# A change to a kernel

A Trainium2 kernel in raw Bass for eight cores. Each change is traced through the code before it is run; then its result is given, and at the end why.

## The inputs

From the reference program:

~~~python
D_MODEL = 1024
BATCH = 8
SEQ = 2048
DEPTH = 1
GRID_W = 64
CTX_LEN = 256
CONV_W = 512
CONV_K = 3
N_HEADS = 8
N_KV_HEADS = 2
HEAD_DIM = 64
ATT_W = N_HEADS * HEAD_DIM
KV_W = N_KV_HEADS * HEAD_DIM
WINDOW = 128
BLOCK = 128
ROPE_BASE = 10000.0
N_GROUPS = 4
EXPERTS_PER_GROUP = 8
N_EXPERTS = N_GROUPS * EXPERTS_PER_GROUP
TOP_K = 2
EXPERT_FF = 256
N_MOD = 6
NORM_EPS = 1e-6
NEG_INF = -1e30
IN_SIZES = (CONV_W, CONV_W, CONV_W, ATT_W, KV_W, KV_W, D_MODEL, D_MODEL)
IN_COLS = sum(IN_SIZES)
KV_OFF = 3 * CONV_W + ATT_W
kernel_name = 'hybrid_shortconv_swa_hmoe_dit_block'
def setup_inputs(seed: int = 0) -> dict:
    key = jax.random.key(seed)
    ks = jax.random.split(key, 24)
    f32 = jnp.float32
    D = D_MODEL
    def nrm(k, shape, scale):
        return jax.random.normal(k, shape, f32) * scale
    return {
        'x': nrm(ks[0], (BATCH, SEQ, D), 1.0),
        'c': nrm(ks[1], (BATCH, D), 1.0),
        'ctx': nrm(ks[2], (BATCH, CTX_LEN, D), 1.0),
        'c_ctx': nrm(ks[3], (D,), 1.0),
        'w_ada': nrm(ks[4], (DEPTH, D, N_MOD * D), 0.5 * D ** -0.5),
        'b_ada': nrm(ks[5], (DEPTH, N_MOD * D), 0.02),
        'norm1_g': 1.0 + nrm(ks[6], (DEPTH, D), 0.01),
        'w_in': nrm(ks[7], (DEPTH, D, IN_COLS), D ** -0.5),
        'w_conv': nrm(ks[8], (DEPTH, CONV_K, CONV_W), CONV_K ** -0.5),
        'b_conv': nrm(ks[9], (DEPTH, CONV_W), 0.02),
        'w_a': nrm(ks[10], (DEPTH, CONV_W, D), CONV_W ** -0.5),
        'w_b': nrm(ks[11], (DEPTH, ATT_W, D), ATT_W ** -0.5),
        'sink': nrm(ks[12], (DEPTH, N_HEADS), 0.5),
        'w_o': nrm(ks[13], (DEPTH, D, D), D ** -0.5),
        'norm2_g': 1.0 + nrm(ks[14], (DEPTH, D), 0.01),
        'w_group': nrm(ks[15], (DEPTH, D, N_GROUPS), D ** -0.5),
        'b_group': nrm(ks[16], (DEPTH, N_GROUPS), 0.01),
        'w_router': nrm(ks[17], (DEPTH, D, N_EXPERTS), D ** -0.5),
        'b_router': nrm(ks[18], (DEPTH, N_EXPERTS), 0.01),
        'w_up': nrm(ks[19], (DEPTH, N_EXPERTS, D, 2 * EXPERT_FF), D ** -0.5),
        'w_down': nrm(ks[20], (DEPTH, N_EXPERTS, EXPERT_FF, D), EXPERT_FF ** -0.5),
        'final_g': 1.0 + nrm(ks[21], (D,), 0.01),
    }
~~~

## The kernel

This version passes the check below. Parts that the changes do not touch are left out, as marked.

~~~python
import math
from contextlib import ExitStack
import numpy as np
import concourse.bass as bass
import concourse.mybir as mybir
from concourse.bass_utils import run_bass_kernel_spmd
F32 = mybir.dt.float32
BF16 = mybir.dt.bfloat16
I32 = mybir.dt.int32
ALU = mybir.AluOpType
AF = mybir.ActivationFunctionType
AX = mybir.AxisListType
L = 2048
CTX = 256
D = 1024
NE = 32
BIG = 1.0e30
CAP = 256
NOV = 15
NST = 2
OOB = float(1 << 20)
NPC = 19
W_Q, W_CX0, W_CX1, W_B, W_GA0, W_GA1, W_GB0, W_GB1 = range(8)
RC_HP, RC_T32, RC_T4, RC_J, RC_E, RC_P, RC_ID, RC_N = 0, 30, 62, 66, 96, 128, 129, 161
class Sched:
    ENGS = ("pe", "act", "dve", "pool", "sp")
    PAGE = 64
    def __init__(self, nc, stack):
        self.nc = nc
        self.stack = stack
        self.ops = []
        self.wr = {}
        self.rd = {}
        self.esem = {e: stack.enter_context(nc.semaphore("sem_" + e)) for e in self.ENGS}
        self.dsems = {}
        self.seg = 0
        self.memo = {}
    def _dsem(self, key):
        if key not in self.dsems:
            self.dsems[key] = self.stack.enter_context(self.nc.semaphore("dsem_%d" % len(self.dsems)))
        return self.dsems[key]
    def cells(self, x):
# ... lines 43 to 45 left out
        row, npart = ap[0]
        es = 4 if x.dtype in (F32, I32) else 2
        off = x.offset
        p0 = off // row
# ... lines 50 to 53 left out
        runs = [(base, es)]
        for s, n in reversed(list(ap)[1:]):
            if s == 0 or n == 1:
                continue
            s = s * es
            if len(runs) == 1 and runs[0][1] == s:
                runs = [(runs[0][0], s * n)]
            else:
                runs = [(b + i * s, w) for i in range(n) for (b, w) in runs]
        pages = set()
        if x.tensor.name.startswith("ps"):
            runs = [(0, 1)]
        pg = self.PAGE if x.tensor.name == "s_B" else 4
# ... lines 67 to 71 left out
        return out
    def op(self, eng, fn, reads=(), writes=(), dma=None):
        oid = len(self.ops)
        deps = set()
        rc = set()
        for r in reads:
            rc.update(self.cells(r))
        wc = set()
        for w in writes:
            wc.update(self.cells(w))
        for c in rc:
            w = self.wr.get(c)
            if w is not None:
                deps.add(w)
            if c[0].startswith("ps"):
                deps.update(v for k, v in self.rd.get(c, {}).items() if k != eng)
        for c in wc:
            w = self.wr.get(c)
            if w is not None:
                deps.add(w)
            r = self.rd.get(c)
            if r:
                deps.update(r.values())
        tag = ("d", oid) if dma is not None else eng
        self.ops.append(dict(eng=eng, fn=fn, deps=deps, dma=dma, sig=False, seg=self.seg))
        for c in rc:
            if c not in wc:
                self.rd.setdefault(c, {})[tag] = oid
        for c in wc:
            self.wr[c] = oid
            self.rd[c] = {}
        return oid
    def emit(self, between):
# ... lines 105 to 151 left out
        def semof(k):
            return self.esem[k[1]] if k[0] == "e" else self._dsem(k[1])
# ... lines 154 to 156 left out
        for sg in range(nseg):
            with nc.Block() as block:
                for e in self.ENGS:
# ... lines 160 to 163 left out
                    def body(eng, lst=lst, fin=fin):
                        for waits, o in lst:
                            for k, v in waits:
                                eng.wait_ge(semof(k), v)
                            ins = o["fn"](eng)
                            if o["tick"] is not None:
                                k, v = o["tick"]
                                ins.then_inc(semof(k), 16 if k[0] == "d" else 1)
                        for k, v in fin:
                            eng.wait_ge(semof(k), v)
# ... lines 174 to 176 left out
def build_program():
    nc = bass.Bass("TRN2", target_bir_lowering=False)
    def DIN(n, s):
        return nc.dram_tensor(n, list(s), F32, kind="ExternalInput").ap()
# ... lines 181 to 183 left out
    wkv_d = DIN("wkv", [128, 8 * 384]); win_d = DIN("win", [8 * 128, 4096]); wc_d = DIN("wc", [128, 12]); bc_d = DIN("bc", [128, 4])
# ... lines 185 to 190 left out
    h2_d = nc.dram_tensor("h2_rows", [L, D], BF16).ap()
    wc16_d = nc.dram_tensor("w_cast", [NE * 384, 2080], BF16).ap()
    acc_d = nc.dram_tensor("acc_rows", [L, D], F32).ap()
    list_d = nc.dram_tensor("slot_list", [NE * L, 2], I32).ap()
    out_d = nc.dram_tensor("out", [L, D], F32, kind="ExternalOutput").ap()
    with ExitStack() as st:
        def SB(n, s, dt):
            return st.enter_context(nc.sbuf_tensor("s_" + n, list(s), dt))
        NBYTES = 203264
        BT = SB("B", [128, NBYTES // 2], BF16)
        def rg(off, n, dt=BF16):
            es = 2 if dt == BF16 else 4
            v = BT[:, off // 2:(off + n * es) // 2]
            return v if dt == BF16 else v.bitcast(dt)
# ... lines 205 to 207 left out
        HT = rg(O_HT, 8 * 2304).rearrange("p (k n) -> p k n", k=8)
        WSr = [rg(O_WS + i * 8192, 4096) for i in range(3)] + [rg(O_W3, 4096)]
# ... lines 210 to 215 left out
        xs8 = [rg(O_MT + i * 4096, 1024, F32) for i in range(8)] + [rg(O_QO + i * 4096, 1024, F32) for i in range(8)]
# ... lines 217 to 225 left out
        MD = rg(O_MD, 2048, F32)
        G1b = MD[:, 0:1024]; G2b = MD[:, 1024:2048]
        O_FR = O_MD + 8192
# ... lines 229 to 248 left out
        ps = [st.enter_context(nc.psum_tensor("ps%d" % i, [128, 512], F32)) for i in range(8)]
        psb = [p[:, :].bitcast(BF16) for p in ps]
        S = Sched(nc, st)
        _bnd = {}
        def bnd(v):
            if v not in _bnd:
                _bnd[v] = nc.gpsimd.to_reg(v)
            return _bnd[v]
        def aps(*xs):
            return [x for x in xs if x is not None and not isinstance(x, (int, float))]
        def TT(out, a, b, op, eng="dve", xr=()):
            S.op(eng, lambda e: e.tensor_tensor(out=out, in0=a, in1=b, op=op), aps(a, b) + list(xr), [out])
        def TS(out, a, s1, s2, op0, op1=None, eng="dve"):
            if op1 is None:
                S.op(eng, lambda e: e.tensor_scalar(out=out, in0=a, scalar1=s1, scalar2=None, op0=op0), aps(a, s1), [out])
            else:
                S.op(eng, lambda e: e.tensor_scalar(out=out, in0=a, scalar1=s1, scalar2=s2, op0=op0, op1=op1), aps(a, s1, s2), [out])
        def STT(out, a, s, b, op0, op1):
            S.op("dve", lambda e: e.scalar_tensor_tensor(out=out, in0=a, scalar=s, in1=b, op0=op0, op1=op1), aps(a, s, b), [out])
        def RED(out, a, op):
            S.op("dve", lambda e: e.tensor_reduce(out=out, in_=a, axis=AX.X, op=op), [a], [out])
        def CP(out, a, eng="dve"):
            S.op(eng, lambda e: e.tensor_copy(out=out, in_=a), [a], [out])
        def RCP(out, a):
            S.op("dve", lambda e: e.reciprocal(out=out, in_=a), [a], [out])
        def MS(out, v, eng="dve"):
            S.op(eng, lambda e: e.memset(out, v), [], [out])
        def ACT(out, a, func, scale=None, bias=None, accum=None):
            kw = {}
            if scale is not None:
                kw["scale"] = scale
            if bias is not None:
                kw["bias"] = bias
            if accum is not None:
                kw["accum_out"] = accum
            S.op("act", lambda e: e.activation(out=out, in_=a, func=func, **kw), aps(a, scale, bias), aps(out, accum))
        def MM(lst, xw=()):
            def fn(e):
                ins = None
                for (o, l, r, s0, s1) in lst:
                    ins = e.matmul(o, lhsT=l, rhs=r, start=s0, stop=s1)
                return ins
            S.op("pe", fn, [l for (_, l, _, _, _) in lst] + [r for (_, _, r, _, _) in lst], [o for (o, _, _, _, _) in lst] + list(xw))
        def TR(lst):
            def fn(e):
                ins = None
                for (o, i_) in lst:
                    ins = e.transpose(o, i_, identb[:])
                return ins
            S.op("pe", fn, [i_ for (_, i_) in lst] + [identb[:]], [o for (o, _) in lst])
        def gdma(out, in_, rd, wr, key):
            S.op("pool", lambda e: e.dma_start(out=out, in_=in_), rd, wr, dma=key)
        def sdma(out, in_, rd, wr, key):
            S.op("sp", lambda e: e.dma_start(out=out, in_=in_), rd, wr, dma=key)
        def expert_of(s):
            return (s % 4) * 8 + s // 4
        PRE = list(range(2, 10)) + list(range(11, 11 + 2 * (NPC - 8), 2))
        _pc = [0]
        def precast(n):
            for _ in range(n):
                if _pc[0] >= NPC:
                    return
                s = PRE[_pc[0]]
                _pc[0] += 1
                r0 = expert_of(s) * 128
                gdma(wc16_d[r0 * 3:r0 * 3 + 384, 0:2048], wmoe_d[r0:r0 + 128, :].rearrange("p (a n) -> (p a) n", a=3), [], [("pc", s)], ("pc", s % 4))
        def ws_load(i, src, n=4096):
            gdma(WSr[i][:, 0:n], src, [], [WSr[i][:, 0:n]], ("ws", i))
        def win_load(i, w):
            ws_load(i, win_d[w * 128:(w + 1) * 128, :])
        def w8(i):
            return WSr[i].rearrange("p (k n) -> p k n", n=512)
        sdma(ccs[:], cc_d, [], [ccs[:]], "c0")
        sdma(bad1[:], bada1_d, [], [bad1[:]], "c1")
        sdma(ng1s[:], ng1_d, [], [ng1s[:]], "c2")
        gdma(identb[:], id_d, [], [identb[:]], "c3")
        for n in range(3):
            ws_load(n, wada_d[n * 128:(n + 1) * 128, :])
        gdma(mslot, wada_d[3 * 128:4 * 128, :], [], [mslot], "ms")
        ws_load(3, wkv_d, 3072)
        sdma(bad2[:], bada2c_d, [], [bad2[:]], "c16")
        sdma(ng2s[:], ng2c_d, [], [ng2s[:]], "c17")
        sdma(wcs[:], wc_d, [], [wcs[:]], "c4")
        sdma(bcs[:], bc_d, [], [bcs[:]], "c5")
        sdma(esb[:], sink_d.rearrange("a b -> (a b)").partition_broadcast(128), [], [esb[:]], "c6")
        sdma(brtb[:], brt_d.partition_broadcast(128), [], [brtb[:]], "c7")
        sdma(rc[:], rc_d, [], [rc[:]], "c8")
        def x_load(t):
            src_d = x_d[t * 128:(t + 1) * 128, :] if t < 16 else ctx_d[(t - 16) * 128:(t - 15) * 128, :]
            sdma(xs8[t % 16], src_d, [], [xs8[t % 16]], ("xs", t % 16))
        for t in range(16):
            x_load(t)
# ... lines 341 to 351 left out
        psm = ps[7]
        mload = [WSr[0], WSr[1], WSr[2], mslot]
        def mod1_chunk(n):
            w = mload[n].rearrange("p (k n) -> p k n", n=512)
            lst = []
            for j in range(4):
                col = (n * 4 + j) * 2
                for k in range(8):
                    lst.append((psm[:, col:col + 2], w[:, k, j * 128:(j + 1) * 128], scb[:, k, :], k == 0, k == 7))
            MM(lst)
        ss = stat[:, 0:20]; rstd = stat[:, 20:40]; ss2 = stat[:, 40:56]; rstd2 = stat[:, 56:72]
        ss3 = stat[:, 72:88]; rstd3 = stat[:, 88:104]
        RD = 1.0 / math.sqrt(D)
        def rs_calc(dst, src):
            ACT(dst, src, AF.Sqrt, bias=stat[:, 105:106])
            RCP(dst, dst)
        GT = [list(range(g * 4, min(g * 4 + 4, 18))) for g in range(5)]
        GB = [(0, 1, 2, 3), (4, 5, 6, 0), (1, 2, 3, 4), (5, 6, 0, 1), (2, 3, 4, 5)]
        def s0_stats(g):
            tl = GT[g]
            for t in tl:
                ACT(junk, xs8[t % 16], AF.Square, scale=RD, accum=ss[:, t:t + 1])
            rs_calc(rstd[:, tl[0]:tl[-1] + 1], ss[:, tl[0]:tl[-1] + 1])
        def s0_tr(g):
            for i, t in enumerate(GT[g]):
                xn = xn4[t % 4]
                TS(xn, xs8[t % 16], rstd[:, t:t + 1], None, ALU.mult)
                if t + 16 < 18:
                    x_load(t + 16)
                TR([(psb[GB[g][k // 2]][:, (k % 2) * 512 + i * 128:(k % 2) * 512 + (i + 1) * 128], xn[:, k * 128:(k + 1) * 128]) for k in range(8)])
        def s0_ev(g):
            n = len(GT[g]) * 128
            c0 = GT[g][0] * 128
            c = 0 if g < 4 else 1
            for k in range(8):
                src = psb[GB[g][k // 2]][:, (k % 2) * 512:(k % 2) * 512 + n]
                dst = HT[:, k, c0:c0 + n]
                sc = A1[:, 2 * k + c:2 * k + c + 1]; bi = B1[:, 2 * k + c:2 * k + c + 1]
                if (k // 2) % 2 == 0:
                    ACT(dst, src, AF.Identity, scale=sc, bias=bi)
                else:
                    TS(dst, src, sc, bi, ALU.mult, ALU.add)
        def m2_load(n):
            gdma(mslot, wada_d[(4 + n) * 128:(5 + n) * 128, :], [], [mslot], "ms")
        def m2_chunk(n, bk):
            w = mslot.rearrange("p (k n) -> p k n", n=512)
            if 2 <= n < 6:
# ... lines 399 to 409 left out
            TT(dst, ps[bk][:], dst, ALU.add)
        def router_fold(bk):
            STT(A2[:], B2[:, 16:32], 1.0, ng2s[:], ALU.add, ALU.mult)
            CP(B2h[:, 0:16], B2[:, 0:16])
            TT(B2h[:, 16:32], B2[:, 0:16], B2h[:, 0:16], ALU.subtract)
            CP(wrtr, wrtf)
            for k in range(8):
                TS(wrt[:, k, :], wrtf[:, k, :], A2[:, 2 * k:2 * k + 1], None, ALU.mult)
            MM([(ps[bk][:, 0:36], B2h[:, h * 16 + 2 * k:h * 16 + 2 * k + 1].to_broadcast([128, 128]), wrtr[:, k, :], h == 0 and k == 0, h == 1 and k == 7)
                for h in range(2) for k in range(8)])
            TT(brtb[:], ps[bk][:, 0:36], brtb[:], ALU.add)
        def rope_unit(ui, wsl, wcol, c, dst, banks, half_bank=None):
            bA, bB = banks
            t0 = c * 512
            MM([(ps[bA][:], wsl[:, k, wcol:wcol + 128], HT[:, k, t0:t0 + 512], k == 0, k == 7) for k in range(8)])
            ACT(qraws[ui % 2], ps[bA][:], AF.Copy)
            return lambda: rope_fin(ui, c, dst, bA, bB)
        def rope_fin(ui, c, dst, bA, bB):
            t0 = c * 512
            MM([(ps[bB][:], pmb[:], qraws[ui % 2], True, True)])
            TT(tmpA[ui % 2], ps[bA][:], C2[:, t0:t0 + 512], ALU.mult)
            TT(tmpB[ui % 2], ps[bB][:], S2[:, t0:t0 + 512], ALU.mult)
            TT(dst, tmpA[ui % 2], tmpB[ui % 2], ALU.add)
        wkv = WSr[3][:, 0:3072].rearrange("p (k n) -> p k n", n=384)
        _pend = [None]
        _ui = [0]
        def rope_push(wsl, wcol, c, dst):
            ui = _ui[0]; _ui[0] += 1
            fin = rope_unit(ui, wsl, wcol, c, dst, ((0, 1), (2, 3), (4, 5))[ui % 3])
            if _pend[0] is not None:
                _pend[0]()
            _pend[0] = fin
        def rope_flush():
            if _pend[0] is not None:
                _pend[0]()
            _pend[0] = None
        def v_group(g, bk):
            lst = []
            for i, t in enumerate(GT[g]):
                for k in range(8):
                    lst.append((ps[bk][:, i * 128:(i + 1) * 128], HT[:, k, t * 128:(t + 1) * 128], wkv[:, k, 256:384], k == 0, k == 7))
            MM(lst)
            nt = len(GT[g])
            for kv in range(2):
                ACT(Vx5[:, g * 4:g * 4 + nt, 1 + 2 * kv, :],
                    ps[bk][:, 0:nt * 128].rearrange("p (t n) -> p t n", n=128)[:, :, kv * 64:(kv + 1) * 64], AF.Copy)
        for n in range(4):
            mod1_chunk(n)
        TT(B1[:], psm[:, 0:32], bad1[:], ALU.add)
        STT(A1[:], B1[:, 16:32], 1.0, ng1s[:], ALU.add, ALU.mult)
        gdma(pmb[:], pm_d, [], [pmb[:]], "c9")
        gdma(C2, c2_d, [], [C2], "c10")
        gdma(S2, s2_d, [], [S2], "c11")
        win_load(0, W_Q)
        win_load(1, W_CX0)
        s0_stats(0)
        s0_stats(1)
        s0_tr(0)
        sdma(MD, bada2_d.partition_broadcast(128), [], [MD], "c12")
        m2_load(0)
        gdma(m01[:], m01_d, [], [m01[:]], "c13")
        sdma(rg(O_FR, 288, F32), wrt_d, [], [wrtf], "c14")
        gdma(umb[:], um_d, [], [umb[:]], "c15")
        s0_ev(0)
        s0_tr(1)
# ... lines 475 to 481 left out
            sdma(list_d.rearrange("(q p n) o -> q p (n o)", p=128, q=2)[hf], fill, [fill], [("listfill", hf)], ("lf", hf))
        for c in range(4):
            for kvh in range(2):
                rope_push(wkv, kvh * 128, c, kT[:, kvh, c * 512:(c + 1) * 512])
        wq = w8(0)
        for kvh in range(2):
            bk = (6, 7)[kvh]
            MM([(ps[bk][:, 0:256], wkv[:, k, kvh * 128:(kvh + 1) * 128], HT[:, k, 2048:2304], k == 0, k == 7) for k in range(8)])
            ACT(kT[:, kvh, 2048:2304], ps[bk][:, 0:256], AF.Copy)
        for g in range(5):
            v_group(g, (6, 7)[g % 2])
        win_load(2, W_CX1)
        win_load(3, W_GA0)
        precast(3)
        for ci in range(4):
            for j in range(4):
                rope_push(wq, j * 128, ci, qT[:, j, ci * 512:(ci + 1) * 512])
            if ci % 2 == 0:
                m2_chunk(ci // 2, 6)
                m2_load(ci // 2 + 1)
                precast(1)
        rope_flush()
        win_load(0, W_B)
        MS(ucv[:, :, 0:1], 0.0)
        MS(ucv[:, :, 2049:2050], 0.0)
        _cb = [0]
        def cx_unit(j, c):
            w = w8(1 if j < 2 else 2)
            jj = j % 2
            bA, bB = ((0, 1), (2, 3), (4, 5))[_cb[0] % 3]
            u = _cb[0] % 2
            _cb[0] += 1
            MM([(ps[bA][:], w[:, k, (2 * jj) * 128:(2 * jj + 1) * 128], HT[:, k, c * 512:(c + 1) * 512], k == 0, k == 7) for k in range(8)])
            MM([(ps[bB][:], w[:, k, (2 * jj + 1) * 128:(2 * jj + 2) * 128], HT[:, k, c * 512:(c + 1) * 512], k == 0, k == 7) for k in range(8)])
            ACT(tmpA[u], ps[bA][:], AF.Copy)
            TT(ucv[:, j, 1 + c * 512:1 + (c + 1) * 512], ps[bB][:], tmpA[u], ALU.mult)
        def conv(j, c):
            o0 = c * 512
            dst = cv32(j, c)
            ACT(dst, ucv[:, j, o0:o0 + 512], AF.Identity, scale=wcs[:, j * 3:j * 3 + 1], bias=bcs[:, j:j + 1])
            STT(dst, ucv[:, j, o0 + 1:o0 + 513], wcs[:, j * 3 + 1:j * 3 + 2], dst, ALU.mult, ALU.add)
            STT(dst, ucv[:, j, o0 + 2:o0 + 514], wcs[:, j * 3 + 2:j * 3 + 3], dst, ALU.mult, ALU.add)
        def cv32(j, c):
            return rg(O_MT + (j * 4 + c) * 2048, 512, F32)
        _m2n = [2]
        for j in range(4):
            for c in range(4):
                cx_unit(j, c)
                if c >= 1:
                    conv(j, c - 1)
                if c == 3 or (j == 1 and c == 1):
                    n = _m2n[0]
                    _m2n[0] += 1
                    m2_chunk(n, 6)
                    m2_load(n + 1)
                    if n == 5:
                        router_fold(7)
            conv(j, 3)
            if j == 1:
                ws_load(1, wa_d)
            if j == 3:
                precast(1)
        for j in range(4):
            for c in range(4):
                bk = (j * 4 + c) % 6
                MM([(ps[bk][:], w8(0)[:, k, j * 128:(j + 1) * 128], HT[:, k, c * 512:(c + 1) * 512], k == 0, k == 7) for k in range(8)])
                TT(cvT[:, j, c * 512:(c + 1) * 512], ps[bk][:], cv32(j, c), ALU.mult)
            if j == 0:
                m2_chunk(7, 7)
            if j == 1:
                win_load(2, W_GA1)
                precast(1)
        ws_load(0, wb_d)
        S.op("act", lambda e: e.activation(out=esb[:], in_=esb[:], func=AF.Exp), [esb[:]], [esb[:]])
        def att_unit(n, kvh, pbi):
            kts = []
            if n > 0:
                kts.append(((n - 1) * 128, n - 1, 0))
            kts.append((n * 128, n, None))
            if n < 15:
                kts.append(((n + 1) * 128, n + 1, 1))
            kts.append((2048, 16, None)); kts.append((2176, 17, None))
            return dict(n=n, kvh=kvh, kts=kts, Pb=Pbs[pbi], i=pbi, qc0=n * 128)
        _sb = [0]
        def att_scores(u, p0):
            pr = u["kts"][p0:p0 + 2]
            if not pr:
                return
            kvh = u["kvh"]; qc0 = u["qc0"]; Pb = u["Pb"]
# ... lines 571 to 577 left out
            MM(lst)
            w = len(pr)
            for hh in range(2):
                ACT(Pb[:, p0:p0 + w, hh * 256:(hh + 1) * 256], ps[bks[hh]][:, 0:w * 256].rearrange("p (t n) -> p t n", n=256), AF.Exp, scale=0.125)
            for i, (kc, vt, mk) in enumerate(pr):
                if mk is not None:
                    v = Pb[:, p0 + i, :].rearrange("p (b n) -> p b n", n=128)
                    TT(v, v, m01[:, mk * 128:(mk + 1) * 128].unsqueeze(1).to_broadcast([128, 4, 128]), ALU.mult, eng="pool")
        def att_pv(u):
            kvh = u["kvh"]; kts = u["kts"]; Pb = u["Pb"]; qc0 = u["qc0"]
            bO = 4 + u["i"]
            nk = len(kts)
            lst = []
            for hh in range(2):
                v0 = (1 + 2 * kvh - hh) * 64
                for i, (kc, vt, mk) in enumerate(kts):
                    lst.append((ps[bO][:, hh * 256:(hh + 1) * 256], Vx[:, vt, v0:v0 + 128], Pb[:, i, hh * 256:(hh + 1) * 256], i == 0, i == nk - 1))
            MM(lst)
            dn = dnr[u["i"]]
            for hh in range(2):
                so = slice(64 * (1 - hh), 64 * (1 - hh) + 64); do_ = slice(64 * hh, 64 * hh + 64)
                TT(dn[do_, :].rearrange("p (j n) -> p j n", n=128), ps[bO][so, hh * 256:(hh + 1) * 256].rearrange("p (j n) -> p j n", n=128),
                   esb[so, kvh * 4 + hh * 2:kvh * 4 + hh * 2 + 2].unsqueeze(2).to_broadcast([64, 2, 128]), ALU.add)
            RCP(dn[:], dn[:])
            for hh in range(2):
                do_ = slice(64 * hh, 64 * hh + 64)
                TT(qT[do_, 2 * kvh:2 * kvh + 2, qc0:qc0 + 128], ps[bO][do_, hh * 256:(hh + 1) * 256].rearrange("p (j n) -> p j n", n=128),
                   dn[do_, :].rearrange("p (j n) -> p j n", n=128), ALU.mult)
        def gate_y(w, oc, c, bY, src):
            return [(ps[bY][:], w[:, k, oc * 128:(oc + 1) * 128], src[:, k, c * 512:(c + 1) * 512], k == 0, k == 3) for k in range(4)]
        def gate_g(w, oc, c, bG):
            return [(ps[bG][:], w[:, k, (oc % 4) * 128:(oc % 4 + 1) * 128], HT[:, k, c * 512:(c + 1) * 512], k == 0, k == 7) for k in range(8)]
        wa_v = WSr[1].rearrange("p (k n) -> p k n", n=1024)
        ga = [(oc, c) for oc in range(8) for c in range(4)]
        units = [att_unit(i // 2, i % 2, i % 2) for i in range(32)]
        for i in range(33):
            if i < 32:
# ... lines 615 to 617 left out
                yl = gate_y(wa_v, oc, c, 7, cvT)
                att_scores(u, 0)
                att_scores(u, 2)
                MM(gl)
                ACT(tmpA[i % 2], ps[6][:], AF.Tanh, scale=0.5)
                att_scores(u, 4)
                MM(yl)
                STT(mT[:, oc, c * 512:(c + 1) * 512], tmpA[i % 2], 1.0, ps[7][:], ALU.add, ALU.mult)
            if i >= 1:
                att_pv(units[i - 1])
            if i == 16:
                win_load(3, W_GB0)
            if i % 4 == 0 and i < 28:
                precast(1)
        win_load(1, W_GB1)
        O_XW = [O_WS + 16384, O_WS + 20480, O_FR, O_FR + 4096, O_KV + 32768, O_KV + 36864] + [O_KV + 12288 + i * 4096 for i in range(4)]
        NXS = len(O_XW)
        xw = [rg(o, 1024, F32) for o in O_XW]
        def xw_load(t):
            if t < 16:
                sdma(xw[t % NXS], x_d[t * 128:(t + 1) * 128, :], [], [xw[t % NXS]], ("xw", t % NXS))
        wos = rg(O_KV, 8192, F32)
        sdma(wos, wo_d, [], [wos], "wos")
        for t in range(6):
            xw_load(t)
        TS(G1b, G1b, 0.5, None, ALU.mult)
        wb_v = WSr[0].rearrange("p (k n) -> p k n", n=1024)
        gbw = [w8(3), w8(1)]
        def gb_unit(i):
            oc, c = i % 8, i // 8
            b0 = (2 * i) % 4
            MM(gate_g(gbw[oc // 4], oc, c, b0 + 1))
            MM(gate_y(wb_v, oc, c, b0, qT))
            ACT(tmpA[i % 2], ps[b0 + 1][:], AF.Tanh, scale=0.5)
            tb = qraws[i % 2]
            STT(tb, tmpA[i % 2], 1.0, ps[b0][:], ALU.add, ALU.mult)
            TT(mT[:, oc, c * 512:(c + 1) * 512], mT[:, oc, c * 512:(c + 1) * 512], tb, ALU.add)
        NH = 4
# ... lines 656 to 658 left out
        CHK = ((0, 6), (6, 6), (12, 4))
        _tm = [O_TM + 4096]
        def tf(n, dt=F32):
            o = _tm[0]
            _tm[0] += n * (2 if dt == BF16 else 4)
            assert _tm[0] <= O_MD
            return rg(o, n, dt)
        r_cnt = tf(32)
# ... lines 667 to 670 left out
        f_pf = tf(12)
        assert _tm[0] <= O_TM + 8192
        _tm[0] = O_TM + 6144
        oc_, cum, cut = tf(32), tf(32), tf(32)
        cmp_ = tf(480).rearrange("p (j n) -> p j n", n=32)
        ej, xj, cj, ok_ = tf(16)[:, 0:15], tf(16)[:, 0:15], tf(16)[:, 0:15], tf(16)[:, 0:15]
        tj, tv = tf(32)[:, 0:30], tf(48)[:, 0:45]
        cmw = rg(20480, 480, F32).rearrange("p (j n) -> p j n", n=32)
        def wo_mm(t):
            xb = xw[t % NXS]
            b0 = 4 if t < 12 else (0, 2, 4, 0)[t - 12]
            for h in range(2):
                bk = b0 + h
                MM([(ps[bk][:], mT[:, k, t * 128:(t + 1) * 128], wof[:, k, h * 512:(h + 1) * 512], k == 0, k == 7) for k in range(8)])
                TT(xb[:, h * 512:(h + 1) * 512], ps[bk][:], xb[:, h * 512:(h + 1) * 512], ALU.add)
            sdma(acc_d[t * 128:(t + 1) * 128, :], xb, [xb], [("acc", t)], ("acc", t % NXS))
        def wo_sq(t):
            ACT(hrow[t % NH], xw[t % NXS], AF.Square, scale=RD, accum=ss2[:, t:t + 1])
            rs_calc(rstd2[:, t:t + 1], ss2[:, t:t + 1])
        def wo_row(t):
            hr = hrow[t % NH]
            ACT(hr, xw[t % NXS], AF.Copy, scale=rstd2[:, t:t + 1])
            sdma(h2_d[t * 128:(t + 1) * 128, :], hr, [hr], [("h2d", t)], ("hrow", t % NH))
            xw_load(t + NXS)
        def n2_tr(t):
            TR([(psb[6][:, k * 128:(k + 1) * 128], hrow[t % NH][:, k * 128:(k + 1) * 128]) for k in range(8)])
            ACT(h2T[t % 2], psb[6].rearrange("p (k n) -> p k n", n=128), AF.Copy)
        def chunk_of(t):
            return min(t // 6, 2)
        def n2_router(t):
            bk = 7
            q = chunk_of(t)
            i = t - CHK[q][0]
            MM([(ps[bk][:, i * 36:(i + 1) * 36], h2T[t % 2][:, k, :], wrt[:, k, :], k == 0, k == 7) for k in range(8)])
            TT(lgb[q % 2][:, i, :], ps[bk][:, i * 36:(i + 1) * 36], brtb[:], ALU.add)
        lkeys = [("list", t, k) for t in range(16) for k in range(2)]
        def route(q):
            t0, n = CHK[q]
# ... lines 709 to 714 left out
            def bc(i, m):
                return sm[:, i, :].unsqueeze(2).to_broadcast([128, n, m])
            RED(sm[:, 0, :], lgg, ALU.max)
            TT(r_gsh, lgg, bc(0, 4), ALU.subtract)
            TT(r_gm, lgg, bc(0, 4), ALU.is_equal)
            TT(r_gm, r_gm, t4, ALU.mult)
            RED(sm[:, 1, :], r_gm, ALU.max)
            yield
            ACT(r_gsh, r_gsh, AF.Exp)
            TT(r_gm, r_gm, bc(1, 4), ALU.is_equal)
            TS(r_gm, r_gm, BIG, -BIG, ALU.mult, ALU.add)
            TT(r_ml.rearrange("p t (g n) -> p t g n", n=8), lge.rearrange("p t (g n) -> p t g n", n=8),
               r_gm.unsqueeze(3).to_broadcast([128, n, 4, 8]), ALU.add)
            RED(sm[:, 2, :], r_ml, ALU.max)
            yield
            def onehot(dst, src, mi):
                TT(dst, src, bc(mi, 32), ALU.is_equal)
                TT(dst, dst, t32, ALU.mult)
                RED(sm[:, 9, :], dst, ALU.max)
                TT(dst, dst, bc(9, 32), ALU.is_equal)
            onehot(r_k1, r_ml, 2)
            yield
            STT(r_ml, r_k1, -BIG, r_ml, ALU.mult, ALU.add)
            RED(sm[:, 3, :], r_ml, ALU.max)
            TT(sm[:, 5, :], sm[:, 3, :], sm[:, 2, :], ALU.subtract)
# ... lines 740 to 751 left out
            w = n * 32
            lst = [(ps[b][:, 224:224 + w], umb[:], r_mk, True, False)]
            for d in range(1, n):
                lst.append((ps[b][:, 224 + d * 32:224 + w], onesb[:], r_mk[:, 0:w - d * 32], False, d == n - 1))
            lst += [(ps[b][:, 416:448], onesb[:], r_mk[:, d * 32:(d + 1) * 32], d == 0, d == n - 1) for d in range(n)]
            MM(lst)
            yield
            pr = ps[b][:, 224:224 + w].rearrange("p (t n) -> p t n", n=32)
            if q == 0:
                CP(r_rb, pr)
                CP(r_cnt, ps[b][:, 416:448])
            else:
                TT(r_rb, pr, r_cnt.unsqueeze(1).to_broadcast([128, n, 32]), ALU.add)
                TT(r_cnt, ps[b][:, 416:448], r_cnt, ALU.add)
            STT(r_rb, r_rb, 32.0, rc[:, RC_E:RC_P].unsqueeze(1).to_broadcast([128, n, 32]), ALU.mult, ALU.add)
            yield
            for k, rk in enumerate((r_k1, r_k2)):
# ... lines 769 to 771 left out
                for i in range(n):
# ... lines 773 to 775 left out
                    S.op("pool", lambda e, pc=pc, pp=pp: e.indirect_dma_start(
                        out=list_d, out_offset=bass.IndirectOffsetOnAxis(ap=pc, axis=0), in_=pp, in_offset=None,
                        bounds_check=bnd(NE * L - 1), oob_is_err=False),
                        [pc, pp, ("listfill", 0), ("listfill", 1)], [("list", t, k)], dma=("disp", q))
                if k == 0:
                    yield
        O_WX = [40960, 61440, O_FR, 73728, 86016, 98304, 110592, 122880, 135168, 147456]
        NB = len(O_WX)
        wx = [rg(o, 6144) for o in O_WX]
        def wup_v(s):
            return wx[s][:, 0:4096].rearrange("p (k n) -> p k n", n=512)
        def wdn_v(s):
            return wx[s][:, 4096:6144].rearrange("p (f n) -> p f n", n=1024)
        NS = NE + NST
        def wload(s, xr=()):
            if s >= NS:
                return
            xr = list(xr)
            b = s % NB
            if s >= NE:
                c = (s - NE) * 3
                ix = ovt[:, c:c + 1]
                S.op("pool", lambda e: e.indirect_dma_start(
                    out=wx[b], out_offset=None, in_=wmoe_d, in_offset=bass.IndirectOffsetOnAxis(ap=ix, axis=0),
                    bounds_check=bnd(NE * 128 - 1), oob_is_err=False), [ix], [wx[b]], dma=("wx", b))
                return
            r0 = expert_of(s) * 128
            if s in PRE:
                sdma(wx[b].rearrange("p (a n) -> p a n", a=3), wc16_d[r0 * 3:r0 * 3 + 384, 0:2048].rearrange("(p a) n -> p a n", a=3),
                     [("pc", s)] + xr, [wx[b]], ("wxs", b))
            else:
                gdma(wx[b], wmoe_d[r0:r0 + 128, :], [], [wx[b]], ("wx", b))
        NG = 3
        xg = [[rg((2 * i + h) * 2048, 1024) for h in range(2)] for i in range(NG)]
        steps = {9: 0, 11: 1, 13: 2, 15: 3, 17: 4, 19: 5, 21: 6, 23: 7, 24: 8, 26: 9, 28: 10, 30: 11}
        todo_row, todo_rt, todo_sq, rt = [], [], [], []
        for i in range(32):
# ... lines 813 to 816 left out
            if i == 8:
                for t in range(6, NXS):
                    xw_load(t)
            if rt:
                next(rt[0], None)
# ... lines 822 to 841 left out
        for _ in rt[0]:
            pass
        for i in range(NG):
            for h in range(2):
                MS(xg[i][h], 0.0, "pool")
        wload(0)
        wload(1)
        r1 = route(1)
        wo_row(11)
# ... lines 851 to 871 left out
        next(r1)
        next(r1)
        n2_router(13)
        n2_tr(14)
        wo_row(15)
        n2_router(14)
        for _ in r1:
            pass
        n2_tr(15)
        n2_router(15)
        for _ in route(2):
            pass
        for s_ in range(2, NB):
            wload(s_)
        S.op("act", lambda e: e.dma_start(out=slst[:, :].rearrange("p (h e) -> p h e", h=2), in_=list_d[0:CAP * NE, :].rearrange("(h p e) o -> p h (e o)", h=2, p=128)), lkeys, [slst[:]], dma="lst")
        ACT(stat[:, 104:105], stat[:, 104:105], AF.Silu)
        jj15 = rc[:, RC_J:RC_E].rearrange("p (j h) -> p j h", h=2)[:, :, 0]
        hp15 = rc[:, RC_HP:RC_HP + 30].rearrange("p (j h) -> p j h", h=2)
        TS(oc_, r_cnt, float(CAP), None, ALU.is_gt)
        for c in range(2, 8):
            STT(oc_, r_cnt, float(CAP * c), oc_, ALU.is_gt, ALU.add)
        CP(cum, oc_)
        for d in (1, 2, 4, 8, 16):
            CP(cut, cum)
            TT(cum[:, d:32], cut[:, d:32], cut[:, 0:32 - d], ALU.add)
        CP(ovn[:], cum[:, 31:32])
# ... lines 898 to 904 left out
        TT(tj3, hp15, cj.unsqueeze(2).to_broadcast([128, 15, 2]), ALU.add)
        TS(tj, tj, float(NE), None, ALU.mult)
        TS(ok_, ej, float(NE), OOB, ALU.is_ge, ALU.mult)
        TT(ok_, ok_, ej, ALU.add)
        TT(tv3[:, :, 1:3], tj3, ok_.unsqueeze(2).to_broadcast([128, 15, 2]), ALU.add)
        TS(tv3[:, :, 0], ej, 128.0, rc[:, RC_P:RC_ID], ALU.mult, ALU.add)
        CP(ovt[:], tv)
        xgT = [rg(12288 + i * 4096, 2048).rearrange("p (k n) -> p k n", n=256) for i in range(2)]
        yb = [[rg(20480 + (2 * i + h) * 4096, 1024, F32) for h in range(2)] for i in range(2)]
        FG = rg(36864, 1024, F32)
        h2k = [("h2d", t) for t in range(16)]
        def idx_col(s, h):
            if s < NE:
                c = h * 64 + expert_of(s) * 2
                return slst[:, c:c + 1], slst[:, c + 1:c + 2].bitcast(F32)
            c = (s - NE) * 4 + h * 2
            return lov[:, c:c + 1], lov[:, c + 1:c + 2].bitcast(F32)
        def gather(s):
            if s >= NS:
                return
            i = s % NG
            for h in range(2):
                col, _ = idx_col(s, h)
                S.op("pool", lambda e, h=h, col=col: e.indirect_dma_start(
                    out=xg[i][h], out_offset=None, in_=h2_d, in_offset=bass.IndirectOffsetOnAxis(ap=col, axis=0),
                    bounds_check=bnd(L - 1), oob_is_err=False), [col] + h2k, [xg[i][h]], dma=("xg", i, h))
        def scatter(s):
            i = s % 2
            if s >= NE:
                before = [("accw", s - d, h) for d in range(1, 5) for h in range(2)]
            elif s >= 4:
                before = [("accw", s - 4, h) for h in range(2)]
            else:
                before = [("acc", t) for t in range(16)]
            for h in range(2):
                col, _ = idx_col(s, h)
                S.op("pool", lambda e, h=h, col=col: e.indirect_dma_start(
                    out=acc_d, out_offset=bass.IndirectOffsetOnAxis(ap=col, axis=0), in_=yb[i][h], in_offset=None,
                    bounds_check=bnd(L - 1), oob_is_err=False, compute_op=ALU.add), [col, yb[i][h]] + before, [("accw", s, h)], dma=("yb", i, h))
        TB = (0, 1); UB = (2, 3); DB = (4, 5, 6, 7)
        def st_T(s):
            i = s % 2
            for q in range(2):
                TR([(psb[TB[q]][:, (k % 4) * 256 + h * 128:(k % 4) * 256 + (h + 1) * 128], xg[s % NG][h][:, k * 128:(k + 1) * 128])
                    for k in range(4 * q, 4 * q + 4) for h in range(2)])
                for k in range(4 * q, 4 * q + 4):
                    src = psb[TB[q]][:, (k % 4) * 256:(k % 4 + 1) * 256]
                    if q == 0:
                        ACT(xgT[i][:, k, :], src, AF.Identity, scale=A2[:, 2 * k:2 * k + 1], bias=B2[:, 2 * k:2 * k + 1])
                    else:
                        TS(xgT[i][:, k, :], src, A2[:, 2 * k:2 * k + 1], B2[:, 2 * k:2 * k + 1], ALU.mult, ALU.add)
        def st_up(s):
            i = s % 2; b = s % NB
            for q in range(2):
                lst = []
                for j in range(2):
                    c0 = (2 * q + j) * 128
                    for k in range(8):
                        lst.append((ps[UB[q]][:, j * 256:(j + 1) * 256], wup_v(b)[:, k, c0:c0 + 128], xgT[i][:, k, :], k == 0, k == 7))
                MM(lst)
            ACT(sil[i], ps[UB[0]][:], AF.Silu)
            TT(actT[i][:, :, :].rearrange("p f n -> p (f n)"), ps[UB[1]][:], sil[i], ALU.mult)
        def st_down(s):
            i = s % 2; b = s % NB
            for h in range(2):
                for n in range(2):
                    bk = DB[2 * h + n]
                    MM([(ps[bk][:], actT[i][:, f, h * 128:(h + 1) * 128], wdn_v(b)[:, f, n * 512:(n + 1) * 512], f == 0, f == 1) for f in range(2)], [("pass", s)] if h == 1 and n == 1 else [])
                    STT(yb[i][h][:, n * 512:(n + 1) * 512], ps[bk][:], idx_col(s, h)[1], G2b[:, n * 512:(n + 1) * 512], ALU.mult, ALU.mult)
        gather(0); gather(1); gather(2)
        sdma(FG, fg_d.partition_broadcast(128), [], [FG], "fg")
        for j in range(NST):
            for h in range(2):
                ix = ovt[:, 3 * j + 1 + h:3 * j + 2 + h]
                o = lov[:, 4 * j + 2 * h:4 * j + 2 * h + 2]
                S.op("pool", lambda e, o=o, ix=ix: e.indirect_dma_start(
                    out=o, out_offset=None, in_=list_d, in_offset=bass.IndirectOffsetOnAxis(ap=ix, axis=0),
                    bounds_check=bnd(NE * L - 1), oob_is_err=False), [ix] + lkeys, [o], dma=("lov", j, h))
        st_T(0); st_up(0)
        for s in range(NS):
            if s + 1 < NS:
                st_T(s + 1)
            st_down(s)
            gather(s + 3)
            for j in range(NB, NS):
                if (j - NB) * 30 // (NS - 1 - NB) == s:
                    wload(j, [("pass", s)])
            if s + 1 < NS:
                st_up(s + 1)
            scatter(s)
        S.seg = 1
        gsem = [st.enter_context(nc.semaphore("gp%d" % i)) for i in range(11)]
        def rest():
            n = nc.values_load(ovn[0:1, 0:1], min_val=0, max_val=NOV, skip_runtime_bounds_check_because="a count of at most NOV by its sum")
            with nc.If(n > NST):
                cnt_ = [0] * len(gsem)
                q0, q1, q2, q3, q4, q5, q6, sp_, sa_, sv_, ss_ = range(11)
                def up(ins, i, v=1):
                    cnt_[i] += v
                    ins.then_inc(gsem[i], v)
                def wt(eng, i):
                    eng.wait_ge(gsem[i], cnt_[i])
                g = nc.gpsimd
                for j in range(NST, NOV):
                    c = j * 3
                    up(g.indirect_dma_start(out=wx[0], out_offset=None, in_=wmoe_d, in_offset=bass.IndirectOffsetOnAxis(ap=ovt[:, c:c + 1], axis=0),
                                            bounds_check=bnd(NE * 128 - 1), oob_is_err=False), q0, 16)
                    up(nc.vector.memset(lov[:, 0:4], int(OOB)), ss_)
                    wt(g, ss_)
                    for h, q in ((0, q5), (1, q6)):
                        up(g.indirect_dma_start(out=lov[:, 2 * h:2 * h + 2], out_offset=None, in_=list_d,
                                                in_offset=bass.IndirectOffsetOnAxis(ap=ovt[:, c + 1 + h:c + 2 + h], axis=0),
                                                bounds_check=bnd(NE * L - 1), oob_is_err=False), q, 16)
                    for eng in (g, nc.vector):
                        wt(eng, q5)
                        wt(eng, q6)
                    for h, q in ((0, q1), (1, q2)):
                        up(g.indirect_dma_start(out=xg[0][h], out_offset=None, in_=h2_d,
                                                in_offset=bass.IndirectOffsetOnAxis(ap=lov[:, 2 * h:2 * h + 1], axis=0),
                                                bounds_check=bnd(L - 1), oob_is_err=False), q, 16)
                    for h, q in ((0, q1), (1, q2)):
                        wt(nc.tensor, q)
# ... lines 1027 to 1069 left out
        def fin_tile(t):
            ACT(junk2, xf[t], AF.Square, scale=RD, accum=ss3[:, t:t + 1])
            rs_calc(rstd3[:, t:t + 1], ss3[:, t:t + 1])
        def fin_out(t):
            STT(xf[t], xf[t], rstd3[:, t:t + 1], FG, ALU.mult, ALU.mult)
            sdma(out_d[t * 128:(t + 1) * 128, :], xf[t], [xf[t]], [("out", t)], ("out", t % 4))
# ... lines 1076 to 1087 left out
    col = (tok % 64).astype(np.float32)
# ... lines 1089 to 1104 left out
def _route_consts():
    p = np.arange(128, dtype=np.float32)
    rc = np.zeros((128, RC_N), dtype=np.float32)
    rc[:, RC_HP:RC_T32] = (np.arange(30) % 2)[None, :] * 128 + p[:, None]
    rc[:, RC_T32:RC_T4] = 32 - np.arange(32)[None, :]
    rc[:, RC_T4:RC_J] = 4 - np.arange(4)[None, :]
    rc[:, RC_J:RC_E] = np.arange(30)[None, :] // 2
    rc[:, RC_E:RC_P] = np.arange(32)[None, :]
    rc[:, RC_P:RC_ID] = p[:, None]
    rc[:, RC_ID:RC_N] = (np.arange(32) % 16)[None, :] * 128 + p[:, None]
    um = (np.arange(128)[:, None] < np.arange(128)[None, :]).astype(np.float32)
    return rc, um
def _rows(w):
    k = w.shape[0] // 128
    return np.ascontiguousarray(w.reshape(k, 128, w.shape[1]).transpose(1, 0, 2).reshape(128, k * w.shape[1]))
def _moe_layout(w_up, w_down):
    up = w_up.reshape(NE, 8, 128, 512).transpose(0, 2, 1, 3).reshape(NE * 128, 4096)
    dn = w_down.reshape(NE, 2, 128, D).transpose(0, 2, 1, 3).reshape(NE * 128, 2048)
    return np.ascontiguousarray(np.concatenate([up, dn], axis=1))
def _win_layout(w):
    b0, cg0, xin0, q0, k0, v0, ga0, gb0 = 0, 512, 1024, 1536, 2048, 2176, 2304, 3328
    kh = [w[:, k0 + h * 64:k0 + (h + 1) * 64] for h in range(2)]
    wkv = _rows(np.concatenate([kh[0], kh[0], kh[1], kh[1], w[:, v0:v0 + 128]], axis=1))
    cx = [np.concatenate([w[:, o + j * 128:o + (j + 1) * 128] for j in (2 * s, 2 * s + 1) for o in (cg0, xin0)], axis=1) for s in range(2)]
    slots = [w[:, q0:q0 + 512], cx[0], cx[1], w[:, b0:b0 + 512], w[:, ga0:ga0 + 512], w[:, ga0 + 512:ga0 + 1024],
             w[:, gb0:gb0 + 512], w[:, gb0 + 512:gb0 + 1024]]
    return wkv, np.ascontiguousarray(np.concatenate([_rows(s) for s in slots], axis=0))
_NC_CACHE = {}
# ... lines 1133 to 1169 left out
~~~

## The check

Each version is built for the chip and then run in the instruction-level simulator with its race detector on. The run must end, and the outputs must be finite and agree with the reference within bounds. A version can fail by a data race, a semaphore race, a deadlock, NaN or inf, wrong values, a read of memory that it has not written, or a refusal by the build. The simulator fills memory that was never written with NaN and refuses most reads of bytes that still belong to an earlier tile.

## Change 1, to the kernel above

~~~diff
--- before.py
+++ after.py
@@ -19,7 +19,7 @@
 NOV = 15
 NST = 2
 OOB = float(1 << 20)
-NPC = 19
+NPC = 22
 W_Q, W_CX0, W_CX1, W_B, W_GA0, W_GA1, W_GB0, W_GB1 = range(8)
 RC_HP, RC_T32, RC_T4, RC_J, RC_E, RC_P, RC_ID, RC_N = 0, 30, 62, 66, 96, 128, 129, 161
 class Sched:
@@ -302,7 +302,9 @@
             S.op("sp", lambda e: e.dma_start(out=out, in_=in_), rd, wr, dma=key)
         def expert_of(s):
             return (s % 4) * 8 + s // 4
-        PRE = list(range(2, 10)) + list(range(11, 11 + 2 * (NPC - 8), 2))
+        PRE = [s for s in range(2, NE) if s not in (10, 13, 15, 18, 21, 24, 26, 29)]
+        assert len(PRE) == NPC
+        SEQ = [0, 1] + list(range(NE, NE + NST)) + list(range(2, NE))
         _pc = [0]
         def precast(n):
             for _ in range(n):
@@ -325,7 +327,6 @@
         for n in range(3):
             ws_load(n, wada_d[n * 128:(n + 1) * 128, :])
         gdma(mslot, wada_d[3 * 128:4 * 128, :], [], [mslot], "ms")
-        ws_load(3, wkv_d, 3072)
         sdma(bad2[:], bada2c_d, [], [bad2[:]], "c16")
         sdma(ng2s[:], ng2c_d, [], [ng2s[:]], "c17")
         sdma(wcs[:], wc_d, [], [wcs[:]], "c4")
@@ -457,6 +458,7 @@
             mod1_chunk(n)
         TT(B1[:], psm[:, 0:32], bad1[:], ALU.add)
         STT(A1[:], B1[:, 16:32], 1.0, ng1s[:], ALU.add, ALU.mult)
+        gdma(WSr[3][:, 0:3072], wkv_d, [xs8[12]], [WSr[3][:, 0:3072]], ("ws", 3))
         gdma(pmb[:], pm_d, [], [pmb[:]], "c9")
         gdma(C2, c2_d, [], [C2], "c10")
         gdma(S2, s2_d, [], [S2], "c11")
@@ -491,8 +493,8 @@
         for g in range(5):
             v_group(g, (6, 7)[g % 2])
         win_load(2, W_CX1)
+        precast(3)
         win_load(3, W_GA0)
-        precast(3)
         for ci in range(4):
             for j in range(4):
                 rope_push(wq, j * 128, ci, qT[:, j, ci * 512:(ci + 1) * 512])
@@ -539,7 +541,7 @@
             conv(j, 3)
             if j == 1:
                 ws_load(1, wa_d)
-            if j == 3:
+            if j in (0, 1, 3):
                 precast(1)
         for j in range(4):
             for c in range(4):
@@ -627,7 +629,7 @@
                 att_pv(units[i - 1])
             if i == 16:
                 win_load(3, W_GB0)
-            if i % 4 == 0 and i < 28:
+            if i in (0, 3, 7, 11, 15, 19, 23, 26):
                 precast(1)
         win_load(1, W_GB1)
         O_XW = [O_WS + 16384, O_WS + 20480, O_FR, O_FR + 4096, O_KV + 32768, O_KV + 36864] + [O_KV + 12288 + i * 4096 for i in range(4)]
@@ -684,6 +686,8 @@
                 MM([(ps[bk][:], mT[:, k, t * 128:(t + 1) * 128], wof[:, k, h * 512:(h + 1) * 512], k == 0, k == 7) for k in range(8)])
                 TT(xb[:, h * 512:(h + 1) * 512], ps[bk][:], xb[:, h * 512:(h + 1) * 512], ALU.add)
             sdma(acc_d[t * 128:(t + 1) * 128, :], xb, [xb], [("acc", t)], ("acc", t % NXS))
+            if t >= 2:
+                xw_load(t + NXS - 2)
         def wo_sq(t):
             ACT(hrow[t % NH], xw[t % NXS], AF.Square, scale=RD, accum=ss2[:, t:t + 1])
             rs_calc(rstd2[:, t:t + 1], ss2[:, t:t + 1])
@@ -691,7 +695,6 @@
             hr = hrow[t % NH]
             ACT(hr, xw[t % NXS], AF.Copy, scale=rstd2[:, t:t + 1])
             sdma(h2_d[t * 128:(t + 1) * 128, :], hr, [hr], [("h2d", t)], ("hrow", t % NH))
-            xw_load(t + NXS)
         def n2_tr(t):
             TR([(psb[6][:, k * 128:(k + 1) * 128], hrow[t % NH][:, k * 128:(k + 1) * 128]) for k in range(8)])
             ACT(h2T[t % 2], psb[6].rearrange("p (k n) -> p k n", n=128), AF.Copy)
@@ -787,11 +790,10 @@
         def wdn_v(s):
             return wx[s][:, 4096:6144].rearrange("p (f n) -> p f n", n=1024)
         NS = NE + NST
-        def wload(s, xr=()):
-            if s >= NS:
-                return
+        def wload(p, xr=()):
             xr = list(xr)
-            b = s % NB
+            b = p % NB
+            s = SEQ[p]
             if s >= NE:
                 c = (s - NE) * 3
                 ix = ovt[:, c:c + 1]
@@ -881,8 +883,8 @@
         n2_router(15)
         for _ in route(2):
             pass
-        for s_ in range(2, NB):
-            wload(s_)
+        for p_ in range(4, 7):
+            wload(p_)
         S.op("act", lambda e: e.dma_start(out=slst[:, :].rearrange("p (h e) -> p h e", h=2), in_=list_d[0:CAP * NE, :].rearrange("(h p e) o -> p h (e o)", h=2, p=128)), lkeys, [slst[:]], dma="lst")
         ACT(stat[:, 104:105], stat[:, 104:105], AF.Silu)
         jj15 = rc[:, RC_J:RC_E].rearrange("p (j h) -> p j h", h=2)[:, :, 0]
@@ -919,28 +921,29 @@
                 return slst[:, c:c + 1], slst[:, c + 1:c + 2].bitcast(F32)
             c = (s - NE) * 4 + h * 2
             return lov[:, c:c + 1], lov[:, c + 1:c + 2].bitcast(F32)
-        def gather(s):
-            if s >= NS:
+        def gather(p):
+            if p >= NS:
                 return
-            i = s % NG
+            i = p % NG
             for h in range(2):
-                col, _ = idx_col(s, h)
+                col, _ = idx_col(SEQ[p], h)
                 S.op("pool", lambda e, h=h, col=col: e.indirect_dma_start(
                     out=xg[i][h], out_offset=None, in_=h2_d, in_offset=bass.IndirectOffsetOnAxis(ap=col, axis=0),
                     bounds_check=bnd(L - 1), oob_is_err=False), [col] + h2k, [xg[i][h]], dma=("xg", i, h))
-        def scatter(s):
-            i = s % 2
-            if s >= NE:
-                before = [("accw", s - d, h) for d in range(1, 5) for h in range(2)]
-            elif s >= 4:
-                before = [("accw", s - 4, h) for h in range(2)]
+        def scatter(p):
+            i = p % 2
+            near = range(max(0, p - 4), p)
+            if SEQ[p] >= NE or any(SEQ[q] >= NE for q in near):
+                before = [("accw", q, h) for q in near for h in range(2)]
             else:
-                before = [("acc", t) for t in range(16)]
+                before = [("accw", p - 4, h) for h in range(2)] if p >= 4 else []
+            if p < 4:
+                before = before + [("acc", t) for t in range(16)]
             for h in range(2):
-                col, _ = idx_col(s, h)
+                col, _ = idx_col(SEQ[p], h)
                 S.op("pool", lambda e, h=h, col=col: e.indirect_dma_start(
                     out=acc_d, out_offset=bass.IndirectOffsetOnAxis(ap=col, axis=0), in_=yb[i][h], in_offset=None,
-                    bounds_check=bnd(L - 1), oob_is_err=False, compute_op=ALU.add), [col, yb[i][h]] + before, [("accw", s, h)], dma=("yb", i, h))
+                    bounds_check=bnd(L - 1), oob_is_err=False, compute_op=ALU.add), [col, yb[i][h]] + before, [("accw", p, h)], dma=("yb", i, h))
         TB = (0, 1); UB = (2, 3); DB = (4, 5, 6, 7)
         def st_T(s):
             i = s % 2
@@ -970,8 +973,8 @@
                 for n in range(2):
                     bk = DB[2 * h + n]
                     MM([(ps[bk][:], actT[i][:, f, h * 128:(h + 1) * 128], wdn_v(b)[:, f, n * 512:(n + 1) * 512], f == 0, f == 1) for f in range(2)], [("pass", s)] if h == 1 and n == 1 else [])
-                    STT(yb[i][h][:, n * 512:(n + 1) * 512], ps[bk][:], idx_col(s, h)[1], G2b[:, n * 512:(n + 1) * 512], ALU.mult, ALU.mult)
-        gather(0); gather(1); gather(2)
+                    STT(yb[i][h][:, n * 512:(n + 1) * 512], ps[bk][:], idx_col(SEQ[s], h)[1], G2b[:, n * 512:(n + 1) * 512], ALU.mult, ALU.mult)
+        gather(0); gather(1)
         sdma(FG, fg_d.partition_broadcast(128), [], [FG], "fg")
         for j in range(NST):
             for h in range(2):
@@ -980,6 +983,10 @@
                 S.op("pool", lambda e, o=o, ix=ix: e.indirect_dma_start(
                     out=o, out_offset=None, in_=list_d, in_offset=bass.IndirectOffsetOnAxis(ap=ix, axis=0),
                     bounds_check=bnd(NE * L - 1), oob_is_err=False), [ix] + lkeys, [o], dma=("lov", j, h))
+        wload(2); wload(3)
+        gather(2)
+        for p_ in range(7, NB):
+            wload(p_, [xg[1][1]])
         st_T(0); st_up(0)
         for s in range(NS):
             if s + 1 < NS:
~~~

### Trace

1. Hunks in order.
- `NPC` 19 → 22; new `PRE` list, an assert, and `SEQ`, which puts overflow passes 32, 33 at positions 2, 3.
- `ws_load(3, wkv_d, 3072)` removed early; re-issued after `A1` with an added read of `xs8[12]`, key `("ws", 3)`.
- `precast(3)` moved before `win_load(3, W_GA0)`; conv-loop precasts at j 0, 1, 3; attention precasts at eight values of i. Keys `("pc", s % 4)`.
- `xw_load(t + NXS)` removed from `wo_row`; `xw_load(t + NXS - 2)` added to `wo_mm` for t ≥ 2. Buffers `xw`, keys `("xw", slot)`.
- `wload`, `gather`, `scatter`, `st_down` indexed by position p through `SEQ`. Buffers `wx`, `xg`, `yb`, `lov`, `acc_d`.
- Early `wload` cut to p 4..6; `wload(2)`, `wload(3)`, `gather(2)` follow the `lov` DMAs; p 7..9 read `xg[1][1]`.

2. Does the assert hold? `range(2, 32)` has 30 entries and 8 are excluded, so 22 = `NPC`. `SEQ` has 2 + 2 + 30 = 34 = `NS` entries; the largest index used is 33.

3. Is every `PRE` expert cast before `wload` reads `wc16_d`? Calls in the old code: 3 + 2 (ci 0, 2) + 1 + 1 + 7 (i = 0, 4, …, 24) = 14 printed, against 19. Five therefore sit in omitted lines. New: 3 + 2 + 3 + 1 + 8 = 17, plus the same 5, gives 22. The increase of 3 equals the increase of `NPC`, and `wload` lists `("pc", s)` among its reads.

4. Can two precasts be in flight on one semaphore `("pc", s % 4)`? The Trainium skill, DMA: Bandwidth & Descriptors, warns that two in-flight DMAs sharing a semaphore can meet a wait early. New `PRE` = 2..9, 11, 12, 14, 16, 17, 19, 20, 22, 23, 25, 27, 28, 30, 31, with keys 2,3,0,1,2,3,0,1,3,0,2,0,1,3,0,2,3,1,3,0,2,3. The old tail 11, 13, …, 31 alternated keys 3, 1 at distance 2. The new minimum distance is also 2. All precasts issue before the first `wload` that reads them. How tick values are assigned for a reused key is in `emit`, which is left out, so this stays open.

5. The `wkv` move. The DMA writes `WSr[3][:, 0:3072]` and is recorded before the `rope_push(wkv, …)` loop, so `op` adds it as writer dependency for those matmuls. The read of `xs8[12]` makes it wait on `x_load(12)`, an SP DMA with no dependencies, so no cycle forms. Slot 12 is never reloaded, since `x_load(t + 16)` runs only for t = 0, 1. `win_load(3, W_GA0)` still follows the `v_group` readers through `self.rd`.

6. The `xw` ring, `NXS` = 6 + 4 = 10. Preloads: t 0..5, then 6..9 at `i == 8`. `wo_mm(2)` loads tile 10 into slot 0, `wo_mm(3)` tile 11 into slot 1, `wo_mm(7)` tile 15 into slot 5; `wo_mm(8)` asks for 16, which `if t < 16` drops. Tiles 10..15 are each loaded once, eight calls before use.

7. Is slot t−2 free at `wo_mm(t)`? `wo_sq(t-2)` and `wo_row(t-2)` read `xw[t-2]`. If recorded earlier, the load waits through `deps.update(r.values())`. If recorded later, they read raw x of tile t+8: wrong values and no race. The calling loop is left out. From `steps`, numbered steps 0..11 fall at i = 9, 11, 13, …, 23, 24, 26, 28, 30; these plausibly match `wo_mm` for t < 12. Calls two apart are separated by 3 or 4 iterations (21→24 and 23→26 are the shortest, t = 6→8 and 7→9, where no load occurs). For t = 2..7 the gap is 4. After the loop the first printed row call is `wo_row(11)`, so rows 0..10 are done inside it, which fits a lag of about one tile. This is supported but not closed.

8. Weight slots. `wload(0)` and `wload(1)` map to s 0, 1, not in `PRE`, so they use `gdma` into slots 0, 1. p 2, 3 map to s 32, 33: indirect loads with `ovt[:, 0:1]` and `ovt[:, 3:4]`, recorded after `CP(ovt[:], tv)`. p 4..9 map to s 2..7, all in `PRE`. In the main loop j runs 10..33 with `(j - 10) * 30 // 23 == s`: j=10 → s 0, j=11 → 1, j=14 → 5, j=20 → 13, j=33 → 30. The trigger s is at least j−10, so `st_down(j-10)` on slot j % 10 is already recorded. Since s+1 ≤ j (31 ≤ 33), the load precedes `st_up(j)`. `st_up` and `st_down` use `b = s % NB` by position, matching `wload`.

9. Does the indirect weight load leave `wx[2]` or `wx[3]` unwritten? With no overflow, `ej` reaches `NE`, the index is 32·128 + p > 4095, and the rows are skipped under `oob_is_err=False`. Formerly positions 32, 33 also used slots 2, 3, but those held the bf16 weights of s 22, 23. Now nothing has loaded weights there first. `wx[2]` is 12288 bytes at `O_FR`, where `xw[2]`, `xw[3]` (fp32) and `wrtf` lived; `wx[3]` is at 73728.

10. What do `st_up(2)` and `st_down(2)` then compute? `st_up(2)` reads fp32 activations as bf16 pairs. The low half-word of an fp32 value has all exponent bits set about once in 256. The 8192 bytes of `xw[2]`, `xw[3]` cover `wup_v(2)` exactly (4096 bf16), so about 2048·128/256 ≈ 1000 elements are NaN or inf, and others are huge. These enter `ps[2]`, `ps[3]`, then `Silu`, `actT`, `ps[4..7]` and `yb`. The scatter indices from `lov` are out of bounds in that case (provided the initial value of `lov`, in omitted lines, is `OOB`), so `acc_d` is spared, but non-finite values arise on the way.

11. Does overflow occur? 4096 assignments over 32 experts give a mean of 128 against `CAP` = 256. The shift term is common to all tokens of a core and skews the routing, so some cores may have one or two experts above 256. For step 10 to stay dormant, all eight cores would need at least one overflow chunk for slot 2. With `NST = 2` sized to cover the usual maximum, a core with none is probable. The contents at 73728 depend on omitted offsets.

12. `gather(2)` reads `lov[:, 0:1]` and `lov[:, 2:3]` after the `lov` DMAs; `gather(3)` at s=0 reads columns 4 and 6. `xg` was zeroed by `MS`, so skipped rows are finite. The wait on `xg[1][1]` depends only on `gather(1)`.

13. Scatter ordering. p=0, 1 wait on the `acc` keys alone; experts 0 and 8 lie in different groups, so their tokens are disjoint. p=2..7 wait on every scatter within four positions, which covers overflow neighbours. From p=8 onward, p−4 has the same `s % 4` group. p=8 (s=6) waits on p=4, which itself waited on p=0..3. p=10 (s=8, group 0) waits on p=6, which waited on 2..5, and p=2 on 0, 1. The chain orders each pair that shares tokens.

14. Weighing. Steps 2, 3, 5, 6, 8, 12, 13 close; 4 and 7 rest on omitted lines. The strongest fault is step 10: stale fp32 bytes used as bf16 weights whenever a core lacks overflow, giving NaN or inf in intermediate tiles. The outputs could remain finite because the scatter is skipped, so a pass remains possible if only outputs are judged. The forecast is a NaN or inf failure in the early overflow passes.

Verdict before the run: it produces NaN or inf (chance of passing: 40 in 100).

### Result

The version produced NaN or inf.

~~~text
NonfiniteError: s_B has 25 nan elements, 0.152587890625%
~~~

## Trying a fix

Steps 9 and 10: 25 NaN at 0.152587890625% means 16384 elements of `s_B`, the size of a 128 by 128 `wup_v` slice. Positions 2 and 3 need finite weights when the indirect load skips; zeroing both slots beforehand supplies them and keeps `SEQ`.

~~~diff
--- before.py
+++ after.py
@@ -884,4 +884,6 @@
         for _ in route(2):
             pass
+        for b_ in (2, 3):
+            MS(wx[b_], 0.0, "pool")
         for p_ in range(4, 7):
             wload(p_)
~~~

The memsets are recorded after the last printed use of the old `xw` tiles and before `wload(2)` and `wload(3)`, so `op` orders them both ways, as it does for `xg`. A skipped load then leaves zero weights and a zero `yb`; a real overflow load replaces them. No space is added. The risks left are the reused precast semaphores of step 4 and the unseen `wo_row` lag of step 7, both of which the NaN may have hidden. Chance of passing: 85 in 100.

The patched version passed the check.

The run confirms that zeroing both slots ends the NaN stop; it was not run on a chip. The patch cures the stale read and keeps `SEQ`. It gives up some freedom on the Pool queue, where two memsets now wait for the slots' last users. No run tested the memset of `wx[3]` alone. The forecast's zero `yb` also needs a finite `lov` gate, whose initial value is left out.

## Why change 1 failed

The rule that decides the case comes from the run: NaN in an operand of `s_B` that a matmul reads stops the program, even where the outputs would not receive it. A skipped indirect load writes nothing, yet `st_up` and `st_down` run regardless.

In the original kernel passes 32 and 33 used slots 2 and 3 after the weights of s 22 and 23, so a skipped load left finite bf16 weights there. Change 1 puts them at positions 2 and 3, before any weights have been loaded into those slots, and slot 2 starts on the bytes of the fp32 tiles `xw[2]` and `xw[3]`.

On a chip (not run) likely only the checker objects: out-of-range `lov` indices keep `yb` out of `acc_d`, given the left-out initial `lov`.

The trace in hindsight. Steps 9 and 10 decided it. The message settles step 14's doubt: intermediate NaN that a matmul reads fails the run. It also supports step 11's guess that some core lacks an overflow chunk for slot 2 or slot 3, though it names neither slot. In step 3 the five precasts in left-out lines are shown only as a lower bound, because `precast` returns once `NPC` casts are issued; a lower bound is enough there.

The patched version keeps step 7's `xw_load` move, step 4's shared `("pc", s % 4)` keys and the new `PRE` and `SEQ`; its pass clears them for the simulator alone.

Steps 3, 4, 7, 9 (`ej`), 10 (`lov`, other users of `O_FR`) and 11 rested on left-out lines or a guess.

To carry over. When a pass whose load may be skipped by `oob_is_err=False` is moved earlier in a buffer ring, check what its slot last held and in which dtype, because the compute that follows reads those bytes anyway.
